# A change to a kernel

A Trainium2 kernel in Tile for eight cores. Each change is traced through the code before it is run; then its result is given, and at the end why.

## The inputs

From the reference program:

~~~python
D_MODEL = 1024
BATCH = 1
SEQ = 1024
DEPTH = 1
N_META = 16
CHUNK = 128
HGRN_HEADS = 4
HGRN_HEAD_DIM = 128
HGRN_WIDTH = HGRN_HEADS * HGRN_HEAD_DIM
CONV_GROUPS = 4
CONV_WIDTH_CH = 512
CONV_K = 3
MIX_WIDTH = HGRN_WIDTH + CONV_WIDTH_CH
IN_PROJ_WIDTH = 4 * HGRN_WIDTH + 3 * CONV_WIDTH_CH
N_EXPERTS = 64
TOP_K = 8
EXPERT_FF = 256
SHARED_FF = 256
ROUTED_SCALE = 2.5
EXPERT_BLOCK = 128
EPS = 1e-6
kernel_name = 'hymba_hgrn2_shortconv_moe'
_drawn_inputs = setup_float32
def setup_float32(seed: int = 0) -> dict:
    key = jax.random.key(0)
    ks = jax.random.split(key, 20)
    nrm = jax.random.normal
    return {
        'x': nrm(ks[0], (BATCH, SEQ, D_MODEL), jnp.float32),
        'meta_tokens': nrm(ks[1], (N_META, D_MODEL), jnp.float32),
        'norm_mix_g': 1.0 + 0.02 * nrm(ks[2], (DEPTH, D_MODEL), jnp.float32),
        'w_in': nrm(ks[3], (DEPTH, D_MODEL, IN_PROJ_WIDTH), jnp.float32) * D_MODEL ** -0.5,
        'lb_table': 0.5 * nrm(ks[4], (DEPTH + 1, HGRN_WIDTH), jnp.float32),
        'hgrn_norm_g': 1.0 + 0.02 * nrm(ks[5], (DEPTH, HGRN_WIDTH), jnp.float32),
        'conv_w': nrm(ks[6], (DEPTH, CONV_K, CONV_WIDTH_CH), jnp.float32) * CONV_K ** -0.5,
        'conv_norm_g': 1.0 + 0.02 * nrm(ks[7], (DEPTH, CONV_WIDTH_CH), jnp.float32),
        'w_out': nrm(ks[8], (DEPTH, MIX_WIDTH, D_MODEL), jnp.float32) * MIX_WIDTH ** -0.5,
        'norm_ffn_g': 1.0 + 0.02 * nrm(ks[9], (DEPTH, D_MODEL), jnp.float32),
        'w_router': nrm(ks[10], (DEPTH, D_MODEL, N_EXPERTS), jnp.float32) * D_MODEL ** -0.5,
        'router_bias': 0.01 * nrm(ks[11], (DEPTH, N_EXPERTS), jnp.float32),
        'w_gate_e': nrm(ks[12], (DEPTH, N_EXPERTS, D_MODEL, EXPERT_FF), jnp.float32) * D_MODEL ** -0.5,
        'w_up_e': nrm(ks[13], (DEPTH, N_EXPERTS, D_MODEL, EXPERT_FF), jnp.float32) * D_MODEL ** -0.5,
        'w_down_e': nrm(ks[14], (DEPTH, N_EXPERTS, EXPERT_FF, D_MODEL), jnp.float32) * EXPERT_FF ** -0.5,
        'w_gate_s': nrm(ks[15], (DEPTH, D_MODEL, SHARED_FF), jnp.float32) * D_MODEL ** -0.5,
        'w_up_s': nrm(ks[16], (DEPTH, D_MODEL, SHARED_FF), jnp.float32) * D_MODEL ** -0.5,
        'w_down_s': nrm(ks[17], (DEPTH, SHARED_FF, D_MODEL), jnp.float32) * SHARED_FF ** -0.5,
        'norm_final_g': 1.0 + 0.02 * nrm(ks[18], (D_MODEL,), jnp.float32),
    }
def setup_float32(seed=0):
    import zlib
    import numpy as np
    out = dict(_drawn_inputs(seed))
    spreads = {}
    factors = {}
    for name, (base, spread) in spreads.items():
        noise = np.random.default_rng([zlib.crc32(name.encode()), seed]).standard_normal(out[name].shape)
        drawn = base * np.exp(spread * noise) if base else spread * noise
        out[name] = __import__('jax').numpy.asarray(drawn.astype(out[name].dtype))
    for name, factor in factors.items():
        out[name] = (out[name] * factor).astype(out[name].dtype)
    return out
def setup_inputs():
    return {k: jnp.asarray(v).astype(jnp.bfloat16) for k, v in setup_float32(0).items()}
~~~

## The kernel

This version passes the check below. Parts that the changes do not touch are left out, as marked.

~~~python
import numpy as np
import concourse.bass as bass
from concourse.libnrt import PhysicalAddress, get_dma_mask_from_physical, logical_to_physical_core_id
from concourse import mybir
from concourse.kernels.custom_comms.mesh import (
    tile_mesh_allgather_device,
    tile_mesh_alltoall_device,
    tile_mesh_reducescatter_device,
)
F32 = mybir.dt.float32
F16 = mybir.dt.float16
BF16 = mybir.dt.bfloat16
U8 = mybir.dt.uint8
U16 = mybir.dt.uint16
U32 = mybir.dt.uint32
I32 = mybir.dt.int32
ACT = mybir.ActivationFunctionType
ALU = mybir.AluOpType
PSUM = bass.MemoryType.PSUM
GROUPS = [list(range(8))]
ALLAX = ("core_a", "core_b", "hbm")
HEADAX = ("core_b", "hbm")
EPS = 1e-6
H = 16
NT = 512
T = H + NT
TOK = 1024
CAP = 192
NCH = CAP // 16
NP = 2
TP = 128 // NP
CP = 1024 // NP
BLK = ((0, 128), (128, CAP - 128))
def input_shard_spec():
    return {
        "w_gate_e": (None, ALLAX, None, None),
        "w_up_e": (None, ALLAX, None, None),
        "w_down_e": (None, ALLAX, None, None),
        "lb_table": (None, HEADAX),
        "hgrn_norm_g": (None, HEADAX),
        "conv_norm_g": (None, HEADAX),
        "conv_w": (None, None, HEADAX),
    }
def _pack(parts, dt):
    off, n, cols = {}, 0, []
    for k, a in parts:
        a = a.reshape(128, -1).astype(dt)
        off[k] = (n, n + a.shape[1])
        n += a.shape[1]
        cols.append(a)
    return np.ascontiguousarray(np.concatenate(cols, 1)), off
def _consts16():
    p = np.arange(128)
    return _pack(
        [
            ("tri", p[:, None] < p[None, :]),
            ("ones", np.ones((128, 128))),
            ("r16", p[:, None] // 8 == p[None, :] % 16),
            ("emask", p[:, None] % 8 == np.arange(8)[None, :]),
            ("tok8", np.repeat(8 * (np.arange(8)[None, :] * 128 + p[:, None] + 1), 8, 1)),
            ("iota16", np.tile(np.repeat(np.arange(16), 8), (128, 8))),
            ("zsel", (np.arange(240)[None, :] == 112 + p[:, None] % 16)),
            ("iotac", np.tile(np.repeat(np.arange(NCH) - 256, 64), (128, 1))),
        ],
        np.float16,
    )
def _consts32():
    p = np.arange(128)
    c = np.arange(NCH)
    return _pack(
        [
            ("psum2", (p[:, None] % TP == p[None, :] % TP)),
            ("cmask", (c[None, :] % 8) == p[:, None] // 16),
            ("dump", np.stack([1025 + p, 1025 + 128 + p % 64], 1)),
        ],
        np.float32,
    )
def kernel(tc, ins, outs):
# ... lines 79 to 93 left out
    part_d = nc.dram_tensor("part_rows", [TOK + CAP, 1024], BF16)
    rows_d = nc.dram_tensor("xn_rows", [TOK, 1024], F16)
    halo_d = nc.dram_tensor("halo_rows", [32, 1024], BF16)
# ... lines 97 to 104 left out
    def after(ins, *deps):
        for d in deps:
            tc.add_manual_dep(
                ins.ins,
                d.ins.name,
                mybir.DependencyInfo(mybir.DependencyClass.Sync, mybir.DependencyReason.DATA),
                reason="pacing",
            )
        return ins
    with ExitStack() as st:
        P = st.enter_context(tc.tile_pool(name="const", bufs=1))
        W = st.enter_context(tc.tile_pool(name="wts", bufs=1))
        MX = ExitStack()
        M = MX.enter_context(tc.tile_pool(name="mix", bufs=1))
        MS = MX.enter_context(tc.tile_pool(name="mixs", bufs=2))
        LD = ExitStack()
# ... lines 121 to 125 left out
        ident = P.tile([128, 128], F16, name="ident")
# ... lines 127 to 129 left out
        for i in range(4):
            t = M.tile([128, 1024], BF16, name=f"xt{i}")
            nc.sync.dma_start(out=t[:], in_=x[bass.ds(s_half * 512 + i * 128, 128), :])
            xt.append(t)
        win = M.tile([128, 8, 7, 128], BF16, name="win")
        win_d = ins["w_in"][0].rearrange("(k p) (g h c) -> p k g h c", p=128, g=7, h=4)
        def load_win(g):
            nc.sync.dma_start(
                out=win[:, :, g, :],
                in_=win_d[:, :, g, bass.ds(s_head, 1), :].rearrange("p k o c -> p k (o c)"),
            )
        load_win(1)
        xh = M.tile([16, 1024], BF16, name="xh")
        nc.sync.dma_start(out=xh[:], in_=halo_d[bass.ds(s_half * 16, 16), :])
        halfm = P.tile([128, 1], F32, name="halfm")
        nc.sync.dma_start(out=halfm[:], in_=half_d[bass.ds(sp, 1)].rearrange("o p c -> (o p) c"))
        vecs = P.tile([32, 128], BF16, name="vecs")
# ... lines 147 to 154 left out
        mask = P.tile([128, 128], U8, name="mask")
        nc.sync.dma_start(out=mask[:], in_=mask_d[:, :])
        xown = P.tile([128, 1024], BF16, name="xown")
        nc.sync.dma_start(out=xown[:], in_=x[bass.ds(sp * 128, 128), :])
        wout = M.tile([128, 8, 1024], BF16, name="wout")
        nc.sync.dma_start(out=wout[:], in_=ins["w_out"][0].rearrange("(k p) n -> p k n", p=128))
        wr = W.tile([128, 8, 64], BF16, name="wr")
        nc.sync.dma_start(out=wr[:], in_=ins["w_router"][0].rearrange("(k p) n -> p k n", p=128))
        gffn = P.tile([128, 1024], BF16, name="gffn")
        nc.sync.dma_start(out=gffn[:], in_=ins["norm_ffn_g"][0:1, :].to_broadcast([128, 1024]))
        rbias = P.tile([128, 64], BF16, name="rbias")
        nc.sync.dma_start(out=rbias[:], in_=ins["router_bias"][0:1, :].to_broadcast([128, 64]))
        k16 = P.tile([128, c16.shape[1]], F16, name="k16")
        nc.sync.dma_start(out=k16[:], in_=c16_d[:, :])
        k32 = P.tile([128, c32.shape[1]], F32, name="k32")
        nc.sync.dma_start(out=k32[:], in_=c32_d[:, :])
        LD.close()
        wgs = W.tile([128, 8, 256], BF16, name="wgs")
        wus = W.tile([128, 8, 256], BF16, name="wus")
        wds = W.tile([128, 2, 1024], BF16, name="wds")
        gfin = P.tile([128, CP], BF16, name="gfin")
        def load_shared(*deps):
            for t, n in ((wgs, "w_gate_s"), (wus, "w_up_s"), (wds, "w_down_s")):
                after(nc.sync.dma_start(out=t[:], in_=ins[n][0].rearrange("(k p) n -> p k n", p=128)), *deps)
        def load_gfin(*deps):
            for c in range(NP):
                after(
                    nc.sync.dma_start(
                        out=gfin[c * TP : (c + 1) * TP, :],
                        in_=ins["norm_final_g"][c * CP : (c + 1) * CP]
                        .rearrange("(o n) -> o n", o=1)
                        .to_broadcast([TP, CP]),
                    ),
                    *deps,
                )
        def zero_rows(p0, p1, *deps):
            zb = z16[:].bitcast(BF16)
            for lo, hi in ((0, TOK // 2), (TOK // 2, TOK), (TOK, TOK + 128))[p0:p1]:
                after(
                    nc.sync.dma_start(
                        out=part_d[lo:hi, :].rearrange("(p r) (h c) -> p (r h) c", p=128, h=2),
                        in_=zb.unsqueeze(1).to_broadcast([128, (hi - lo) // 64, 512]),
                    ),
                    *deps,
                )
            if p1 < 4:
                return
            after(
                nc.sync.dma_start(
                    out=part_d[TOK + 128 :, :].rearrange("p (h c) -> p h c", h=2),
                    in_=zb[0 : CAP - 128].unsqueeze(1).to_broadcast([CAP - 128, 2, 512]),
                ),
                *deps,
            )
        wge, wue, wde = {}, {}, {}
        def load_expert(pool, e, parts, *deps):
            for dst, nm, n in ((wge, "wge", "w_gate_e"), (wue, "wue", "w_up_e"), (wde, "wde", "w_down_e")):
                if nm[1] not in parts:
                    continue
                t = pool.tile([128, 2, 1024] if nm == "wde" else [128, 8, 256], BF16, name=f"{nm}{e}")
                d = nc.sync.dma_start(out=t[:], in_=ins[n][0, e].rearrange("(k p) n -> p k n", p=128))
                after(d, *deps)
                dst[e] = t
        def C16(k):
            return k16[:, o16[k][0] : o16[k][1]]
        def C32(k):
            return k32[:, o32[k][0] : o32[k][1]]
        onesb = P.tile([128, 128], BF16, name="onesb")
        nc.gpsimd.memset(onesb[:], 1.0)
        one1 = P.tile([128, 1], F32, name="one1")
        nc.gpsimd.memset(one1[:], 1.0)
        epst = P.tile([128, 1], F32, name="epst")
        nc.gpsimd.memset(epst[:], EPS)
        z16 = P.tile([128, 512], F16, name="z16")
        nc.gpsimd.memset(z16[:], 0.0)
        h1 = P.tile([128, 1024], F32, name="h1")
        xT2 = P.tile([128, 8, 128], F16, name="xT2")
        xrow = P.tile([128, 1024], F16, name="xrow")
        gates = P.tile([128, 64], F16, name="gates")
        vT = P.tile([128, 32], F32, name="vT")
        gR = P.tile([128, 8, 8], F16, name="gR")
        def rstd_of(ss, n, dst):
            nc.scalar.activation(dst, ss, ACT.Ln, scale=1.0 / n, bias=epst[0 : dst.shape[0], :])
            nc.scalar.activation(dst, dst, ACT.Exp, scale=-0.5)
        with MX:
            xT = M.tile([128, 8, T], F16, name="xT")
            with tc.tile_pool(name="psM", bufs=1, space=PSUM) as ps, tc.manual_schedule(
                engines={mybir.EngineType.PE, mybir.EngineType.Activation, mybir.EngineType.DVE}
            ):
                SPL = ((0, 256), (256, T))
                def warm(n):
                    wps = ps.tile([128, 512], F32, name="b6")
                    for _ in range(n):
                        nc.tensor.matmul(wps[:], lhsT=z16[:, 0:128], rhs=z16[:], start=True, stop=True)
                warm(14)
                hm1 = M.tile([128, 1], F32, name="hm1")
                identb = M.tile([32, 32], BF16, name="identb")
                nc.vector.tensor_copy(identb[:], ident[0:32, 0:32])
                xns = {}
                def norm(i):
                    src = xh if i == 0 else xt[i - 1]
                    n = 16 if i == 0 else 128
                    ss = MS.tile([128, 1], F32, name="ss", bufs=4)
                    sq = MS.tile([128, 1024], BF16, name="sq", bufs=1)
                    nc.scalar.activation(sq[0:n, :], src[0:n, :], ACT.Square, accum_out=ss[0:n, :])
                    rs = MS.tile([128, 1], F32, name="rs", bufs=4)
                    rstd_of(ss[0:n, :], 1024, rs[0:n, :])
                    xns[i] = (src, n, rs)
                def scale(i):
                    src, n, rs = xns[i]
                    xn = MS.tile([128, 1024], F16, name="xn", bufs=3)
                    nc.vector.tensor_scalar_mul(xn[0:n, :], src[0:n, :], rs[0:n, :])
                    xns[i] = (xn, n)
                def trans(i, bank):
                    xn, n = xns[i]
                    pt = ps.tile([128, 8, 128], F16, name=bank)
                    for k in range(8):
                        nc.tensor.transpose(pt[:, k, 0:n], xn[0:n, k * 128 : (k + 1) * 128], ident[0:n, 0:n])
                    xns[i] = (pt, n)
                def evac(i):
                    pt, n = xns[i]
                    c0 = NT if i == 0 else (i - 1) * 128
                    nc.vector.tensor_tensor(
                        xT[:, :, c0 : c0 + n],
                        pt[:, :, 0:n],
                        vT[:, 0:8].unsqueeze(2).to_broadcast([128, 8, n]),
                        op=ALU.mult,
                    )
                pjt = {}
                def proj_half(g, j):
                    if j == 0:
                        pjt[g] = ps.tile([128, 2, 512], F32, name="pp", bufs=2)
                    a0, a1 = SPL[j]
                    for k in range(8):
                        nc.tensor.matmul(
                            pjt[g][:, j, 0 : a1 - a0],
                            lhsT=win[:, k, g, :],
                            rhs=xT[:, k, a0:a1],
                            start=(k == 0),
                            stop=(k == 7),
                        )
# ... lines 296 to 299 left out
                pv = ps.tile([128, 32], BF16, name="b5")
# ... lines 301 to 320 left out
                lb = M.tile([128, 4], F32, name="lb")
# ... lines 322 to 329 left out
                def proj(g):
                    proj_half(g, 0)
                    proj_half(g, 1)
                    return pjt[g]
                def tokens(t, g, fn):
                    for j, (a0, a1) in enumerate(((0, 256), (256, NT))):
                        fn(t[:, a0:a1], pjt[g][:, j, 0:256])
                ez = M.tile([128, T], F32, name="ez")
                lf = M.tile([128, T], F32, name="lf")
                kk = M.tile([128, T], F32, name="kk")
                b = M.tile([128, 1 + NT], F32, name="b")
                bh = M.tile([128, H], F32, name="bh")
                nc.gpsimd.memset(b[:, 0:1], 0.0)
                def decays(j):
                    a0, a1 = SPL[j]
                    nc.scalar.activation(ez[:, a0:a1], pjt[1][:, j, 0 : a1 - a0], ACT.Exp, scale=-1.0)
                    nc.scalar.activation(ez[:, a0:a1], ez[:, a0:a1], ACT.Ln, bias=one1[:])
                    nc.scalar.activation(ez[:, a0:a1], ez[:, a0:a1], ACT.Exp, scale=-1.0)
                    nc.scalar.activation(lf[:, a0:a1], ez[:, a0:a1], ACT.Ln, scale=omlb, bias=lbf)
                def keys(j):
                    a0, a1 = SPL[j]
                    nc.vector.tensor_tensor_scan(
                        b[:, 1 + a0 : 1 + min(a1, NT)],
                        one1[:, 0:1].to_broadcast([128, min(a1, NT) - a0]),
                        lf[:, a0 : min(a1, NT)],
                        0.0 if j == 0 else b[:, a0 : a0 + 1],
                        op0=ALU.mult,
                        op1=ALU.add,
                    )
                    nc.vector.tensor_scalar(kk[:, a0:a1], ez[:, a0:a1], nomlb, omlb, op0=ALU.mult, op1=ALU.add)
# ... lines 360 to 364 left out
                pvt = ps.tile([128, 4, 128], F32, name="b5")
# ... lines 366 to 374 left out
                pvh = ps.tile([16, 128], F32, name="b6")
# ... lines 376 to 388 left out
                q = M.tile([128, NT], F32, name="q")
                tokens(q, 0, lambda o, i_: nc.scalar.copy(o, i_))
                qx = q[:]
                vv = M.tile([128, 4, 128], F16, name="vv")
                nc.scalar.copy(vv[:], pvt[:])
                vh = M.tile([16, 128], F16, name="vh")
                nc.scalar.copy(vh[:], pvh[:])
                proj(5)
                ed = M.tile([128, T], F32, name="ed")
# ... lines 398 to 405 left out
                LV = (64, 32, 16)
                lev = {}
                for L in LV:
# ... lines 409 to 411 left out
                    ek = M.tile([128, nb, L], F32, name=f"ek{L}")
                    eq = M.tile([128, nb, L], F32, name=f"eq{L}")
                    nc.gpsimd.tensor_tensor(eq[:], bv[:, :, 1, :], ref, op=ALU.subtract)
                    lev[L] = (ek, eq, nb, bv, ref)
                def lev_sub(L):
                    ek, eq, nb, bv, ref = lev[L]
                    nc.vector.tensor_tensor(ek[:], ref, bv[:, :, 0, :], op=ALU.subtract)
                def lev_exp(L):
                    ek, eq, nb, bv, ref = lev[L]
                    nc.scalar.activation(ek[:], ek[:], ACT.Exp)
                    nc.scalar.activation(eq[:], eq[:], ACT.Exp)
                def lev_mul(L):
                    ek, eq, nb, bv, ref = lev[L]
                    kv = kx.rearrange("p (n a l) -> p n a l", a=2, l=L)
                    qv = qx.rearrange("p (n a l) -> p n a l", a=2, l=L)
                    kt_ = M.tile([128, nb, L], F16, name=f"kt{L}")
                    qt_ = M.tile([128, nb, L], F16, name=f"qt{L}")
                    g_k = nc.vector.tensor_mul(kt_[:], ek[:], kv[:, :, 0, :])
                    nc.gpsimd.tensor_mul(qt_[:], eq[:], qv[:, :, 1, :])
                    if L == 16:
                        zero_rows(0, 4, g_k)
                        load_expert(W, 0, "gu", g_k)
                    return kt_, qt_
                dcc = M.tile([128, 2, 4], F32, name="dcc")
# ... lines 436 to 438 left out
                kh = M.tile([128, T], F16, name="kh")
                nc.vector.tensor_mul(kh[:], ed[:], kk[:])
                nc.scalar.activation(dcc[:], dcc[:], ACT.Exp)
                pkt = ps.tile([128, 5, 128], F16, name="b6")
# ... lines 443 to 447 left out
                khT = M.tile([128, 5, 128], F16, name="khT")
                nc.vector.tensor_copy(khT[:, 0:4, :], pkt[:, 0:4, :])
                nc.vector.tensor_copy(khT[0:16, 4, :], pkt[0:16, 4, :])
                u = M.tile([128, 2 + NT], F32, name="u")
# ... lines 452 to 457 left out
                ekd = M.tile([128, 32, 16], F32, name="ekd")
                eqd = M.tile([128, 32, 16], F32, name="eqd")
                nc.vector.tensor_tensor(ekd[:], ref, bv, op=ALU.subtract)
                pdS = ps.tile([128, 4, 128], F32, name="b5")
                pdh = ps.tile([128, 128], F32, name="b7")
# ... lines 463 to 466 left out
                S = M.tile([128, 5, 128], F32, name="S")
                S16 = M.tile([128, 128], F16, name="S16")
# ... lines 469 to 478 left out
                stR = M.tile([128, 8, 128], F16, name="stR")
# ... lines 480 to 484 left out
                qe = M.tile([128, 4, 128], F32, name="qe")
# ... lines 486 to 491 left out
                pA = ps.tile([128, 4, 128], F32, name="b8")
# ... lines 493 to 514 left out
                qh = M.tile([128, 4, 128], F16, name="qh")
                nc.gpsimd.tensor_mul(qh[:], qe[:], qx.rearrange("p (c t) -> p c t", c=4))
                yc = M.tile([128, NT], F32, name="yc")
                nc.scalar.mul(yc[:], u[:, 0:NT], vT[:, 20:21])
                pD = ps.tile([128, 4, 128], F32, name="b7")
# ... lines 520 to 523 left out
                Sc = M.tile([128, 4, 128], F16, name="Sc")
# ... lines 525 to 534 left out
                def groupnorm(pss, src, n, dst):
                    sq = MS.tile([128, NT], BF16, name="gsq")
                    nc.scalar.activation(sq[:], src, ACT.Square)
                    nc.tensor.matmul(pss[:], lhsT=onesb[:], rhs=sq[:], start=True, stop=True)
                    nc.scalar.activation(dst, pss[:], ACT.Ln, scale=1.0 / n, bias=epst[:])
                    nc.scalar.activation(dst, dst, ACT.Exp, scale=-0.5)
                pcn = ps.tile([128, NT], F32, name="b6")
                rc = M.tile([128, NT], F32, name="rc")
                groupnorm(pcn, yc[:], 128, rc[:])
                eg = M.tile([128, NT], F32, name="eg")
# ... lines 545 to 547 left out
                Sin = M.tile([128, 128], F32, name="Sin")
# ... lines 549 to 551 left out
                Sall = M.tile([128, 4, 128], F16, name="Sall")
# ... lines 553 to 556 left out
                pO = ps.tile([128, 4, 128], F32, name="b5")
# ... lines 558 to 562 left out
                ro = M.tile([128, NT], F32, name="ro")
                pcn2 = ps.tile([128, NT], F32, name="b8")
                groupnorm(pcn2, pOf, 128, ro[:])
                yS = M.tile([128, 8, 2, 128], F16, name="yS")
# ... lines 567 to 580 left out
                oe = M.tile([128, NT], F32, name="oe")
# ... lines 582 to 594 left out
                yR = M.tile([128, 8, 256], F16, name="yR")
# ... lines 596 to 598 left out
            yL = M.tile([128, 4, 2, 128], F16, name="yL")
# ... lines 600 to 602 left out
            with tc.tile_pool(name="psD", bufs=1, space=PSUM) as psD:
                po = psD.tile([128, 2, 512], F32, name="po")
                ss2 = M.tile([128, 2], F32, name="ss2")
                sq = M.tile([128, 1024], BF16, name="sq2")
# ... lines 607 to 620 left out
                ss = MS.tile([128, 1], F32, name="ssx")
                nc.vector.tensor_add(ss[:], ss2[:, 0:1], ss2[:, 1:2])
                rs = MS.tile([128, 1], F32, name="rsx")
                rstd_of(ss[:], 1024, rs[:])
                pt = psD.tile([128, 8, 128], F16, name="pt")
# ... lines 626 to 633 left out
                pl = psD.tile([128, 64], F32, name="pl")
                for k in range(8):
                    nc.tensor.matmul(pl[:], lhsT=xT2[:, k, :], rhs=wr[:, k, :], start=(k == 0), stop=(k == 7))
                sc = M.tile([128, 64], F32, name="sc")
# ... lines 638 to 640 left out
                sb = M.tile([128, 64], F32, name="sb")
                nc.vector.tensor_add(sb[:], sc[:], rbias[:])
                t8 = M.tile([128, 8], F32, name="t8")
                nc.vector.max(t8[:], sb[:])
                rp = M.tile([128, 64], F32, name="rp")
                nc.vector.match_replace(rp[:], t8[:], sb[:], -1e30)
                mk = M.tile([128, 64], F32, name="mk")
                nc.vector.tensor_tensor(mk[:], rp[:], sb[:], op=ALU.is_lt)
                gsum = M.tile([128, 1], F32, name="gsum")
# ... lines 650 to 654 left out
        with tc.tile_pool(name="moe", bufs=1) as Q, tc.tile_pool(name="moes", bufs=2) as QS:
            with tc.collective(replica_groups=GROUPS, shared_outs=[gR[:], rows_d[:, :]], sems=2) as cc:
# ... lines 657 to 664 left out
                )
                cc.wait_inc(cc.sems[0], i0, acquire=[gR[:]])
                cc.wait_inc(cc.sems[1], i1, acquire=[rows_d[:, :]])
            tc.keep_in_program_order(nc.scalar.preload_act_table_set("silu_and_others"))
            rowi = Q.tile([128, 2, 8], U32, name="rowi")
            rowg = Q.tile([128, 2, 8], U32, name="rowg")
            RW = Q.tile([128, 2, 2, 8], F32, name="RW")
            with tc.tile_pool(name="psI", bufs=1, space=PSUM) as psI:
                ps = psI.tile([128, 4, 128], F32, name="pgu0")
# ... lines 674 to 683 left out
                sl = Q.tile([128, 2, 128], F32, name="sl")
                nc.scalar.activation(sl[:], ps[:, 0:2, :], ACT.Silu)
                hs = Q.tile([128, 2, 128], BF16, name="hs")
                nc.vector.tensor_tensor(hs[:], sl[:], ps[:, 2:4, :], op=ALU.mult)
                pd = psI.tile([128, 2, 512], F32, name="pds")
# ... lines 689 to 698 left out
                Ms = Q.tile([128, 8, 8], F16, name="Ms")
# ... lines 700 to 702 left out
                xrt = [
                    [Q.tile([128, 1024], F16, name=f"xr{b_}_{i}") for b_ in range(2)] for i in range(3)
                ]
                hbuf = [Q.tile([128, 2, 256], BF16, name=f"h_{i}") for i in range(2)]
# ... lines 707 to 710 left out
                pp = psI.tile([128, 8, 8], F32, name="pp")
# ... lines 712 to 720 left out
                pn = psI.tile([1, 8, 8], F32, name="pn")
                nc.tensor.matmul(pn[:], lhsT=C16("ones")[:, 0:1], rhs=Ms[:], start=True, stop=True)
                pos = Q.tile([128, 64], I32, name="pos")
# ... lines 724 to 731 left out
                jp = Q.tile([128, 64], I32, name="jp")
                nc.vector.tensor_scalar(jp[:], pos[:], 15, None, op0=ALU.bitwise_and)
                jc = Q.tile([128, 64], I32, name="jc")
                nc.vector.tensor_scalar(jc[:], pos[:], 4, None, op0=ALU.arith_shift_right)
                j16 = Q.tile([128, 2, 64], F16, name="j16")
                nc.vector.tensor_copy(j16[:, 0, :], jp[:])
                nc.vector.tensor_copy(j16[:, 1, :], jc[:])
                def tab(k, n):
                    return C16(k).rearrange("p (i q) -> p i q", i=n)
                A = Q.tile([128, 8, 16, 8], F16, name="A")
# ... lines 742 to 747 left out
                B0 = Q.tile([128, NCH, 64], F16, name="B0")
# ... lines 749 to 751 left out
                B = Q.tile([128, 2, NCH, 64], F16, name="B")
# ... lines 753 to 761 left out
                pD = psI.tile([128, 2, NCH, 8], F32, name="pDi")
# ... lines 763 to 770 left out
                Dm = Q.tile([128, 2, NCH, 8], F16, name="Dm")
# ... lines 772 to 777 left out
                pL = psI.tile([128, 2, NCH, 8], F32, name="pL")
                g_pl = nc.tensor.matmul(pL[:], lhsT=C16("r16"), rhs=Dm[:], start=True, stop=True)
                wps = psI.tile([128, 512], F32, name="wps")
                for _ in range(11):
                    after(nc.tensor.matmul(wps[:], lhsT=z16[:, 0:128], rhs=z16[:], start=True, stop=True), g_pl)
                LM = Q.tile([128, 2, 8, NCH], F32, name="LM")
# ... lines 784 to 791 left out
                t3 = Q.tile([128, 2, 8], F32, name="t3")
                nc.vector.tensor_scalar(t3[:], RW[:, 0], 0.125, -1.0, op0=ALU.mult, op1=ALU.add)
                g_rw = nc.vector.tensor_scalar_max(rowg[:], t3[:], 0.0)
                t2 = Q.tile([128, 2, 8], F32, name="t2")
# ... lines 796 to 803 left out
                g_li = nc.vector.tensor_tensor(rowi[:], t3[:], t2[:], op=ALU.add)
                g_h1 = after(
                    nc.vector.tensor_tensor(h1[:], h1[:], pds[:].rearrange("p a b -> p (a b)"), op=ALU.add), g_li
                )
                hsp = Q.tile([128, 2, 1024], BF16, name="hsp")
                after(nc.gpsimd.tensor_copy(hsp[:, 0], h1[:]), g_h1)
                nc.gpsimd.tensor_sub(hsp[:, 1], h1[:], hsp[:, 0])
                zselb = Q.tile([128, 240], BF16, name="zselb")
                after(nc.gpsimd.tensor_copy(zselb[:], C16("zsel")), g_h1)
                identb2 = Q.tile([128, 128], BF16, name="identb2")
                after(nc.gpsimd.tensor_copy(identb2[:], ident[:]), g_h1)
                load_expert(W, 3, "ud", g_h1)
                load_gfin(g_h1)
                cnt = Q.tile([1, 8], F32, name="cnt")
                nc.vector.reduce_sum(cnt[:], pn[:].rearrange("p t e -> p e t"), axis=mybir.AxisListType.X)
                cmx = Q.tile([1, 1], F32, name="cmx")
                nc.vector.reduce_max(cmx[:], cnt[:], axis=mybir.AxisListType.X)
                over = Q.tile([1, 1], I32, name="over")
                nc.vector.tensor_scalar(over[:], cmx[:], float(CAP), None, op0=ALU.is_gt)
            with tc.tile_pool(name="psE", bufs=1, space=PSUM) as psE:
# ... lines 824 to 827 left out
                def gather(e):
                    xr[e] = []
                    for b_, (r0, n) in enumerate(BLK):
                        g = xrt[e % 3][b_]
                        nc.gpsimd.indirect_dma_start(
                            out=g[0:n, :],
                            out_offset=None,
                            in_=rows_d[:, :],
                            in_offset=bass.IndirectOffsetOnAxis(ap=rowg[0:n, b_, e : e + 1], axis=0),
                            compute_op=ALU.bypass,
                        )
                        xr[e].append(g)
                def transp(e):
                    g = QS.tile([128, 8, CAP], F16, name="xg")
                    for h in range(2):
                        pt = psE.tile([128, 4, 2, 128], F16, name=f"pt{h}")
# ... lines 844 to 858 left out
                def gate_up(e):
                    pg = psE.tile([128, 2, CAP], F32, name="pg")
                    pu = psE.tile([128, 2, CAP], F32, name="pu")
# ... lines 862 to 871 left out
                    s_ = QS.tile([128, 2, CAP], F32, name="s_")
# ... lines 873 to 878 left out
                def down(e):
                    for b_, (r0, n) in enumerate(BLK):
                        pd = psF.tile([128, 2, 512], F32, name=f"pd{b_}")
                        for j in range(2):
                            for f in range(2):
                                nc.tensor.matmul(
                                    pd[:, j, :],
                                    lhsT=hx[e][:, f, r0 : r0 + 128],
                                    rhs=wde[e][:, f, j * 512 : (j + 1) * 512],
                                    start=(f == 0),
                                    stop=(f == 1),
                                )
                        ye = QS.tile([128, 1024], BF16, name=f"ye{b_}")
                        g_ = RW[0:n, 1, b_, e : e + 1]
                        if b_ == 0:
                            nc.vector.tensor_scalar_mul(ye[0:n, :], pd[0:n].rearrange("p a b -> p (a b)"), g_)
                        else:
                            nc.scalar.mul(ye[0:n, :], pd[0:n].rearrange("p a b -> p (a b)"), g_)
                        sc_ = nc.gpsimd.indirect_dma_start(
                            out=part_d[:, :],
                            out_offset=bass.IndirectOffsetOnAxis(ap=rowi[0:n, b_, e : e + 1], axis=0),
                            in_=ye[0:n, :],
                            in_offset=None,
                            compute_op=ALU.add,
                        )
                        if b_ == 1:
                            tc.declare_no_dep(sc_.ins, first.ins, reason="the two row blocks of an expert are disjoint")
                        else:
                            first = sc_
                def overflow():
                    gO = Q.tile([128, 8, 8], F32, name="gO")
# ... lines 910 to 917 left out
                    fx = Q.tile([128, 8, 2, 512], F16, name="aR")
                    for tt in range(8):
                        rt = Q.tile([128, 2, 1024], F16, name="sqf")
                        nc.sync.dma_start(out=rt[:, 0, :], in_=rows_d[tt * 128 : tt * 128 + 128, :])
                        for h in range(2):
                            pt = psE.tile([128, 4, 2, 128], F16, name=f"pt{h}")
# ... lines 924 to 932 left out
                    for hf in range(2):
                        acc = [
                            Q.tile([128, 1024], F32, name=n_) for n_ in ("wge5", "wue5", "wde5", "wge6")
# ... lines 936 to 938 left out
                        for e in range(8):
# ... lines 940 to 944 left out
                            ):
                                t = Q.tile([128, i_, 2048 // i_], BF16, name=n_)
# ... lines 947 to 950 left out
                            pf = [psE.tile([128, 2, 512], F32, name=f"pd{i_}") for i_ in range(2)]
# ... lines 952 to 961 left out
                            s_ = Q.tile([128, 2, 512], F32, name="wue6")
                            nc.scalar.activation(s_[:], pf[0][:], ACT.Silu)
                            h_ = Q.tile([128, 2, 512], BF16, name="of")
                            nc.vector.tensor_tensor(h_[:], s_[:], pf[1][:], op=ALU.mult)
                            for i_ in range(4):
                                for j in range(2):
                                    po = psE.tile([128, 512], F32, name=f"pt{j}")
                                    for f in range(2):
# ... lines 970 to 975 left out
                                        )
                                    aj = acc[i_][:, j * 512 : (j + 1) * 512]
                                    nc.vector.scalar_tensor_tensor(
                                        aj, po[:], gO[:, hf * 4 + i_, e : e + 1], aj, op0=ALU.mult, op1=ALU.add
                                    )
                        for i_ in range(4):
                            ob = Q.tile([128, 2, 1024], BF16, name="sqf")
                            nc.vector.tensor_copy(ob[:, 0, :], acc[i_][:])
                            r0 = hf * 512 + i_ * 128
                            nc.sync.dma_start(out=part_d[r0 : r0 + 128, :], in_=ob[:, 0, :])
                for e in range(3):
                    gather(e)
# ... lines 988 to 1003 left out
                for e in range(8):
# ... lines 1005 to 1011 left out
                    if e == 5:
                        oA = [Q.tile([128, 4, CP], BF16, name=n_) for n_ in ("wge4", "wue4", "wde4", "wge5")]
                        for t in oA:
                            nc.vector.memset(t[:], 0.0)
            aR = Q.tile([128, NP, 8 // NP, 1024], BF16, name="aR")
            part_q = part_d[0:TOK, :].rearrange("(s q g p) c -> q s g p c", s=8, q=NP, p=16)
            with tc.collective(replica_groups=GROUPS, shared_outs=[aR[:]], sems=NP) as cc:
                incs = [
                    cc.remote_dma_broadcast_einops(
# ... lines 1021 to 1027 left out
                for q in range(NP):
                    cc.wait_inc(cc.sems[q], incs[q], acquire=[aR[:, q]])
            tc.keep_in_program_order(nc.scalar.preload_act_table_set("natural_log_exp_and_others"))
            ofs = []
            with tc.tile_pool(name="psG", bufs=1, space=PSUM) as psG, tc.manual_schedule(
                engines={mybir.EngineType.PE, mybir.EngineType.DVE, mybir.EngineType.Activation}
            ):
                wp = psG.tile([128, 512], F32, name="wp")
                pr = [psG.tile([128, CP], F32, name=f"pr{q}") for q in range(NP)]
                pq = [psG.tile([128, 1], F32, name=f"pq{q}") for q in range(NP)]
                def warm2(n):
                    for _ in range(n):
                        nc.tensor.matmul(wp[:], lhsT=z16[:, 0:128], rhs=z16[:], start=True, stop=True)
                for q in range(NP):
                    nc.tensor.matmul(pr[q][:], lhsT=z16[:, 0:128], rhs=z16[:, 0:CP], start=True, stop=False)
                    for c in range(NP):
                        for i_ in range(2):
                            nc.tensor.matmul(
                                pr[q][c * TP : (c + 1) * TP, :],
                                lhsT=identb2[:, q * TP : (q + 1) * TP],
                                rhs=hsp[:, i_, c * CP : (c + 1) * CP],
                                start=False,
                                stop=False,
                            )
                warm2(24)
                for q in range(NP):
                    n_g = 8 // NP
                    for c in range(NP):
                        for g in range(n_g):
                            m0 = 112 - c * TP - 16 * g
                            nc.tensor.matmul(
                                pr[q][:],
                                lhsT=zselb[:, m0 : m0 + 128],
                                rhs=aR[:, q, g, c * CP : (c + 1) * CP],
                                start=False,
                                stop=(c == NP - 1 and g == n_g - 1),
                            )
                    sq = Q.tile([128, CP], BF16, name=f"sqq{q}")
                    ss = Q.tile([128, 1], F32, name=f"ssq{q}")
                    nc.scalar.activation(sq[:], pr[q][:], ACT.Square, accum_out=ss[:])
                    hg = Q.tile([128, CP], F32, name=f"hg{q}")
                    nc.vector.tensor_mul(hg[:], pr[q][:], gfin[:])
                    nc.tensor.matmul(pq[q][:], lhsT=C32("psum2"), rhs=ss[:], start=True, stop=True)
                    rs = Q.tile([128, 1], F32, name=f"rsq{q}")
                    rstd_of(pq[q][:], 1024, rs[:])
                    of = Q.tile([128, CP], BF16, name=f"of{q}")
                    nc.vector.tensor_scalar_mul(of[:, 0 : CP // 2], hg[:, 0 : CP // 2], rs[:])
                    nc.scalar.mul(of[:, CP // 2 :], hg[:, CP // 2 :], rs[:])
                    ofs.append(of)
            with tc.collective(replica_groups=GROUPS, shared_outs=[t[:] for t in oA], sems=NP) as cc:
                for arm in tc.SwitchCoreId([mybir.EngineType.Pool]):
                    rank = arm.logical % 8
                    first = arm.logical - rank
                    def phys(r):
                        return logical_to_physical_core_id(first + r, arm.node_id_4, trn_type="TRN2")
                    dst = PhysicalAddress.from_phys(phys(0))
                    for q in range(NP):
                        cc.remote_dma(
                            oA[2 * q + rank // 4][:, rank % 4, :],
# ... lines 1087 to 1089 left out
                            routing_id=dst.rid,
                            dma_engine_mask=get_dma_mask_from_physical(phys(rank), phys(0)),
                        )
                    if rank == 0:
                        for q in range(NP):
                            cc.wait_inc(
                                cc.sems[q],
                                sum(get_dma_mask_from_physical(phys(r), phys(0)).bit_count() for r in range(8)),
                                acquire=[t[:] for t in oA[2 * q : 2 * q + 2]],
                            )
            out_v = out[0].rearrange("(r q t) (g c) -> q g t r c", r=8, q=NP, g=NP)
            for q in range(NP):
                for i in range(2):
                    for c in range(NP):
                        nc.sync.dma_start(
                            out=out_v[q, c][:, 4 * i : 4 * i + 4, :],
                            in_=oA[2 * q + i][c * TP : (c + 1) * TP],
                        )
~~~

## The check

Each version is built for the chip and then run in the instruction-level simulator with its race detector on. The run must end, and the outputs must be finite and agree with the reference within bounds. A version can fail by a data race, a semaphore race, a deadlock, NaN or inf, wrong values, a read of memory that it has not written, or a refusal by the build. The simulator fills memory that was never written with NaN and refuses most reads of bytes that still belong to an earlier tile. Tile gives a tile its slot at its first write; tiles of one tag take their slots in the order in which the code first writes them, while other ready work may be reordered; a deadlock over slots is found when the kernel is built.

## Change 1, to the kernel above

~~~diff
--- before.py
+++ after.py
@@ -27,9 +27,10 @@
 TOK = 1024
 CAP = 192
 NCH = CAP // 16
-NP = 2
+NP = 4
 TP = 128 // NP
 CP = 1024 // NP
+ZS = NP * 16 * (8 // NP - 1) + NP - 1
 BLK = ((0, 128), (128, CAP - 128))
 def input_shard_spec():
     return {
@@ -59,7 +60,12 @@
             ("emask", p[:, None] % 8 == np.arange(8)[None, :]),
             ("tok8", np.repeat(8 * (np.arange(8)[None, :] * 128 + p[:, None] + 1), 8, 1)),
             ("iota16", np.tile(np.repeat(np.arange(16), 8), (128, 8))),
-            ("zsel", (np.arange(240)[None, :] == 112 + p[:, None] % 16)),
+            ("zsel", np.arange(128 + ZS)[None, :] == ZS + NP * (p[:, None] % 16)),
+            (
+                "isel",
+                (np.arange(127 + NP)[None, None, :] == NP - 1 + NP * (p[:, None, None] % TP))
+                & (p[:, None, None] // TP == np.arange(NP)[None, :, None]),
+            ),
             ("iotac", np.tile(np.repeat(np.arange(NCH) - 256, 64), (128, 1))),
         ],
         np.float16,
@@ -69,7 +75,7 @@
     c = np.arange(NCH)
     return _pack(
         [
-            ("psum2", (p[:, None] % TP == p[None, :] % TP)),
+            ("psum2", (p[:, None] // NP == p[None, :] // NP)),
             ("cmask", (c[None, :] % 8) == p[:, None] // 16),
             ("dump", np.stack([1025 + p, 1025 + 128 + p % 64], 1)),
         ],
@@ -177,16 +183,15 @@
             for t, n in ((wgs, "w_gate_s"), (wus, "w_up_s"), (wds, "w_down_s")):
                 after(nc.sync.dma_start(out=t[:], in_=ins[n][0].rearrange("(k p) n -> p k n", p=128)), *deps)
         def load_gfin(*deps):
-            for c in range(NP):
-                after(
-                    nc.sync.dma_start(
-                        out=gfin[c * TP : (c + 1) * TP, :],
-                        in_=ins["norm_final_g"][c * CP : (c + 1) * CP]
-                        .rearrange("(o n) -> o n", o=1)
-                        .to_broadcast([TP, CP]),
-                    ),
-                    *deps,
-                )
+            after(
+                nc.sync.dma_start(
+                    out=gfin[:].rearrange("(t g) c -> t g c", g=NP),
+                    in_=ins["norm_final_g"]
+                    .rearrange("(o g c) -> o g c", o=1, g=NP)
+                    .to_broadcast([TP, NP, CP]),
+                ),
+                *deps,
+            )
         def zero_rows(p0, p1, *deps):
             zb = z16[:].bitcast(BF16)
             for lo, hi in ((0, TOK // 2), (TOK // 2, TOK), (TOK, TOK + 128))[p0:p1]:
@@ -805,13 +810,6 @@
                 g_h1 = after(
                     nc.vector.tensor_tensor(h1[:], h1[:], pds[:].rearrange("p a b -> p (a b)"), op=ALU.add), g_li
                 )
-                hsp = Q.tile([128, 2, 1024], BF16, name="hsp")
-                after(nc.gpsimd.tensor_copy(hsp[:, 0], h1[:]), g_h1)
-                nc.gpsimd.tensor_sub(hsp[:, 1], h1[:], hsp[:, 0])
-                zselb = Q.tile([128, 240], BF16, name="zselb")
-                after(nc.gpsimd.tensor_copy(zselb[:], C16("zsel")), g_h1)
-                identb2 = Q.tile([128, 128], BF16, name="identb2")
-                after(nc.gpsimd.tensor_copy(identb2[:], ident[:]), g_h1)
                 load_expert(W, 3, "ud", g_h1)
                 load_gfin(g_h1)
                 cnt = Q.tile([1, 8], F32, name="cnt")
@@ -917,7 +915,7 @@
                     )
                     fx = Q.tile([128, 8, 2, 512], F16, name="aR")
                     for tt in range(8):
-                        rt = Q.tile([128, 2, 1024], F16, name="sqf")
+                        rt = Q.tile([128, 2, 1024], F16, name="hsp")
                         nc.sync.dma_start(out=rt[:, 0, :], in_=rows_d[tt * 128 : tt * 128 + 128, :])
                         for h in range(2):
                             pt = psE.tile([128, 4, 2, 128], F16, name=f"pt{h}")
@@ -961,7 +959,7 @@
                                         )
                             s_ = Q.tile([128, 2, 512], F32, name="wue6")
                             nc.scalar.activation(s_[:], pf[0][:], ACT.Silu)
-                            h_ = Q.tile([128, 2, 512], BF16, name="of")
+                            h_ = Q.tile([128, 2, 512], BF16, name="wde6")
                             nc.vector.tensor_tensor(h_[:], s_[:], pf[1][:], op=ALU.mult)
                             for i_ in range(4):
                                 for j in range(2):
@@ -979,7 +977,7 @@
                                         aj, po[:], gO[:, hf * 4 + i_, e : e + 1], aj, op0=ALU.mult, op1=ALU.add
                                     )
                         for i_ in range(4):
-                            ob = Q.tile([128, 2, 1024], BF16, name="sqf")
+                            ob = Q.tile([128, 2, 1024], BF16, name="hsp")
                             nc.vector.tensor_copy(ob[:, 0, :], acc[i_][:])
                             r0 = hf * 512 + i_ * 128
                             nc.sync.dma_start(out=part_d[r0 : r0 + 128, :], in_=ob[:, 0, :])
@@ -1009,8 +1007,16 @@
                     down(e)
                     if e + 3 < 8:
                         gather(e + 3)
+                    if e == 2:
+                        hsp = Q.tile([128, 2, 1024], BF16, name="hsp")
+                        nc.vector.tensor_copy(hsp[:, 0], h1[:])
+                        nc.vector.tensor_sub(hsp[:, 1], h1[:], hsp[:, 0])
+                        zselb = Q.tile([128, 128 + ZS], BF16, name="zselb")
+                        nc.vector.tensor_copy(zselb[:], C16("zsel"))
+                        iselb = Q.tile([128, NP, 127 + NP], BF16, name="iselb")
+                        nc.vector.tensor_copy(iselb[:].rearrange("p a b -> p (a b)"), C16("isel"))
                     if e == 5:
-                        oA = [Q.tile([128, 4, CP], BF16, name=n_) for n_ in ("wge4", "wue4", "wde4", "wge5")]
+                        oA = [Q.tile([128, 8, CP], BF16, name=n_) for n_ in ("wge4", "wue4", "wde4", "wge5")]
                         for t in oA:
                             nc.vector.memset(t[:], 0.0)
             aR = Q.tile([128, NP, 8 // NP, 1024], BF16, name="aR")
@@ -1034,19 +1040,18 @@
             ):
                 wp = psG.tile([128, 512], F32, name="wp")
                 pr = [psG.tile([128, CP], F32, name=f"pr{q}") for q in range(NP)]
-                pq = [psG.tile([128, 1], F32, name=f"pq{q}") for q in range(NP)]
+                pqt = psG.tile([128, NP], F32, name="pq")
                 def warm2(n):
                     for _ in range(n):
                         nc.tensor.matmul(wp[:], lhsT=z16[:, 0:128], rhs=z16[:], start=True, stop=True)
                 for q in range(NP):
-                    nc.tensor.matmul(pr[q][:], lhsT=z16[:, 0:128], rhs=z16[:, 0:CP], start=True, stop=False)
                     for c in range(NP):
                         for i_ in range(2):
                             nc.tensor.matmul(
-                                pr[q][c * TP : (c + 1) * TP, :],
-                                lhsT=identb2[:, q * TP : (q + 1) * TP],
+                                pr[q][:],
+                                lhsT=iselb[:, q, NP - 1 - c : NP - 1 - c + 128],
                                 rhs=hsp[:, i_, c * CP : (c + 1) * CP],
-                                start=False,
+                                start=(c == 0 and i_ == 0),
                                 stop=False,
                             )
                 warm2(24)
@@ -1054,7 +1059,7 @@
                     n_g = 8 // NP
                     for c in range(NP):
                         for g in range(n_g):
-                            m0 = 112 - c * TP - 16 * g
+                            m0 = ZS - c - NP * 16 * g
                             nc.tensor.matmul(
                                 pr[q][:],
                                 lhsT=zselb[:, m0 : m0 + 128],
@@ -1067,9 +1072,9 @@
                     nc.scalar.activation(sq[:], pr[q][:], ACT.Square, accum_out=ss[:])
                     hg = Q.tile([128, CP], F32, name=f"hg{q}")
                     nc.vector.tensor_mul(hg[:], pr[q][:], gfin[:])
-                    nc.tensor.matmul(pq[q][:], lhsT=C32("psum2"), rhs=ss[:], start=True, stop=True)
+                    nc.tensor.matmul(pqt[:, q : q + 1], lhsT=C32("psum2"), rhs=ss[:], start=True, stop=True)
                     rs = Q.tile([128, 1], F32, name=f"rsq{q}")
-                    rstd_of(pq[q][:], 1024, rs[:])
+                    rstd_of(pqt[:, q : q + 1], 1024, rs[:])
                     of = Q.tile([128, CP], BF16, name=f"of{q}")
                     nc.vector.tensor_scalar_mul(of[:, 0 : CP // 2], hg[:, 0 : CP // 2], rs[:])
                     nc.scalar.mul(of[:, CP // 2 :], hg[:, CP // 2 :], rs[:])
@@ -1083,7 +1088,7 @@
                     dst = PhysicalAddress.from_phys(phys(0))
                     for q in range(NP):
                         cc.remote_dma(
-                            oA[2 * q + rank // 4][:, rank % 4, :],
+                            oA[q][:, rank, :],
                             ofs[q][:],
                             remote_sem=cc.sems[q],
                             pid=dst.pnc,
@@ -1095,13 +1100,8 @@
                             cc.wait_inc(
                                 cc.sems[q],
                                 sum(get_dma_mask_from_physical(phys(r), phys(0)).bit_count() for r in range(8)),
-                                acquire=[t[:] for t in oA[2 * q : 2 * q + 2]],
+                                acquire=[oA[q][:]],
                             )
-            out_v = out[0].rearrange("(r q t) (g c) -> q g t r c", r=8, q=NP, g=NP)
+            out_v = out[0].rearrange("(r q t) (g c) -> q (t g) r c", r=8, q=NP, g=NP)
             for q in range(NP):
-                for i in range(2):
-                    for c in range(NP):
-                        nc.sync.dma_start(
-                            out=out_v[q, c][:, 4 * i : 4 * i + 4, :],
-                            in_=oA[2 * q + i][c * TP : (c + 1) * TP],
-                        )
+                nc.sync.dma_start(out=out_v[q], in_=oA[q][:])
~~~

### Trace

1. The hunks in order.
 - `NP = 4` gives TP = 32 and CP = 256; `ZS` = 4·16·1 + 3 = 67.
 - `zsel` is rebuilt with 195 columns, and `isel` is new with 4·131 = 524 columns. Both are in `k16`.
 - `psum2` now groups rows by `p // NP`.
 - `load_gfin` becomes one DMA into `gfin[:].rearrange("(t g) c -> t g c", g=NP)`.
 - The GpSimd builds of `hsp`, `zselb` and `identb2` are removed.
 - In `overflow`, tag `sqf` becomes `hsp` (twice) and `of` becomes `wde6`.
 - At `e == 2`, DVE builds `hsp`, `zselb` and `iselb`; `oA` tiles become [128, 8, 256].
 - `pqt` is one [128, 4] PSUM tile. The z16 seed matmul goes and `iselb` matmuls write all of `pr[q]`.
 - `m0` changes, `pqt` columns replace `pq[q]`, `remote_dma` targets `oA[q][:, rank, :]`, and output is one DMA per q.

2. `zsel`: column 67 + 4(p%16) is set. With `m0 = ZS - c - NP*16*g`, the column hit in the slice is m = c + 64g + 4(p%16).
 - First trip c=0, g=0: m0 = 67, and the slice ends at 195, the exact width.
 - Middle trip c=2, g=0: m0 = 65.
 - Last trip c=3, g=1: m0 = 0.
 - With t = 16g + p%16, m = 4t + c, and t covers 0..31.
 No index leaves the table.

3. `isel`: the broadcast shapes are (128,1,131) and (128,4,1), so the array is (128,4,131) and `_pack` flattens it to 524. The slice starts at 3−c, so 3−c+m = 3+4(p%32) gives m = 4(p%32)+c. For c=0 the slice is 3:131, for c=3 it is 0:128. Rows p//32 == q select the tokens of block q. This is the same 4t+c layout as step 2. The slice starts at odd bf16 elements; the Trainium skill's SBUF page asks only for a multiple of the element size, which holds.

4. Does dropping the z16 matmul leave part of `pr[q]` without a first write? The first `iselb` matmul has `start=(c == 0 and i_ == 0)` and covers all 128 partitions and 256 columns, writing zeros where nothing is selected. The rest accumulate, ending with `stop` at c=3, g=1. One group owns each bank, so no other start clears its bits. That closes it.

5. PSUM banks of psG: `wp` takes 2 KiB, one bank; `pr0..3` take 1 KiB each, padded to a bank; `pqt` takes one. Total 6 of 8. Four separate `pq` tiles would have made 9, so the merge is needed.

6. Can `pqt` columns clash? Matmul q=1 writes column 1 of the bank that ACT reads for column 0. Its rhs `ss` for q=1 comes from `nc.scalar.activation(sq[:], pr[q][:], ACT.Square, ...)`, which in the manual ACT order follows the Ln and Exp of q=0. So column 0 has been read before the PE write, and Tile's bank tracking serialises the pair besides. The start clears bits, not data, and each column is its own complete group.

7. `psum2` with p//4 sums rows 4t..4t+3, the four column blocks of token t, and `rstd_of(..., 1024, ...)` divides by the full width. That agrees with the layout.

8. Does moving `hsp` to `e == 2` leave a reader without data? `h1` is final at `g_h1`. `hsp[:, 0]` precedes `tensor_sub` in data order, and all readers are in psG afterwards. The three tiles are bf16 in SBUF, legal for DVE, and the 0/1 tables are exact in bf16.

9. Tag `hsp` is shared with `rt` and `ob`, both 4096 bytes. If `overflow()` were called after e=2, `rt` would wait on `hsp`, which is live until psG. The call is left out. However, `acc` uses tag `wge5`, and `oA` holds `wge5` from `e == 5` to the end, so in the passing version the call precedes that point. The diff context shows the tail of the loop body without the call, so lines 988-1003 are the likely place, although lines 1005-1008 are hidden too. `h_` on `wde6` needs 2048 of 4096 bytes. Whether the hidden weight names include `wde6` is not visible and is not guessed at.

10. Space: `k16` grows by 479·2 = 958 bytes and `gfin` shrinks by 512. In the moe pool, `sqf` (4096) and `of` (2048) disappear, while `identb2` (256) becomes `iselb` (1048). `oA` stays at 4096 each, `aR` at 16384. Growth in the const pool is about 450 bytes, and the total cannot be formed.

11. Output: `"(r q t) (g c) -> q (t g) r c"` has t stepping 1024 and g stepping 256, so (t g) is one dim of 128 with step 256. Row 4t+g of `oA[q]` therefore lands at token t, columns 256g on. Partition is dim 0 on the SBUF side, step one row. `remote_dma` fills slot `rank` 0..7, and the wait on `cc.sems[q]` acquires `oA[q][:]`, read by that q's DMA. Correct.

12. `load_gfin`: row 4t+g must hold `norm_final_g[256g : 256g+256]`.
 - The destination `gfin[:].rearrange("(t g) c -> t g c", g=NP)` has dims [4 rows, 32], [1 row, 4], [1, 256].
 - The source is [0, 32], [256, 4], [1, 256]. Its step-0 and step-256 dims cannot be folded into one, so the pair (t g) cannot be taken as one partition dim on both sides.
 Is a second dim that steps a whole partition addressed as meant? The Trainium skill's DMA page names this case: an SBUF-side access pattern whose non-leading dim steps whole partitions builds and runs, but the DGE takes the partition from dim 0 alone and applies later steps inside that partition's row. The exemption for a destination walked through a shape register does not fit, as no such register appears in the printed lines.

13. By that rule, for t=0 the run g=0 lands in partition 0 of `gfin`. Runs g=1, 2, 3 land 512, 1024 and 1536 bytes further in partition 0, past the 512-byte row, in whatever is allocated there. For t=1 it is partition 4, and for t=31 partition 124. Partitions 4t+1, 4t+2 and 4t+3 of `gfin` get nothing.

14. Does anything else write those partitions? `load_gfin(g_h1)` is the only writer printed. The removed code wrote `gfin[c * TP : (c + 1) * TP, :]` per block, partition in dim 0. The first reader is `nc.vector.tensor_mul(hg[:], pr[q][:], gfin[:])` at q=0, over all 128 partitions. Ninety-six of them would be unwritten.

15. Weighing: the selection tables, PSUM grouping, `pqt`, tags and output mapping hold in the printed lines. The `gfin` destination is the one access against a stated rule, and if it is applied as stated it fails on every schedule. The first symptom would be the read of never-written `gfin` rows, with NaN behind it. What remains open is whether an access pattern read flat would place the rows as intended, in which case the version should pass. Forecast: a read of unwritten memory at the `gfin` multiply, held with moderate confidence.

Verdict before the run: it reads memory that it has not written, or goes out of bounds (chance of passing: 46 in 100).

### Result

The version read memory that it had not written, or went out of bounds.

~~~text
concourse.bass_interp.WorkerFailure: Worker process crashed during simulation: 1 (exit code 1), 2 (exit code 1), 3 (exit code 1), 4 (exit code 1), 5 (exit code 1), 6 (exit code 1), 7 (exit code 1), 8 (exit code 1)
Worker 1 raised ValueError: gfin_164: access pattern [[1024, 32], [1, 1024]] at element offset 0, with 2-byte elements, spans bytes [0, 2048) of each partition, counted from the tensor's first byte there, but the tensor's bytes there are [0, 512). On trn2 a run past the end does not wrap into the next partition: it lands on whatever is allocated after the tensor in the same one. Keep the access inside the tensor, or allocate one tensor that covers the whole range
(The other workers' errors are in this exception's `raised`, and on stderr.)
~~~

## Trying a fix

Steps 12 and 13 of the trace already found this fault. The message's `gfin_164` is the `load_gfin` destination: its g and c dims (4 and 256) fold to [1, 1024], 2048 bytes from each fourth partition, against a 512-byte row. The repair fills every row through partition dim 0.

~~~diff
--- before.py
+++ after.py
@@ -184,13 +184,12 @@
                 after(nc.sync.dma_start(out=t[:], in_=ins[n][0].rearrange("(k p) n -> p k n", p=128)), *deps)
         def load_gfin(*deps):
-            after(
-                nc.sync.dma_start(
-                    out=gfin[:].rearrange("(t g) c -> t g c", g=NP),
-                    in_=ins["norm_final_g"]
-                    .rearrange("(o g c) -> o g c", o=1, g=NP)
-                    .to_broadcast([TP, NP, CP]),
-                ),
-                *deps,
-            )
+            for t in range(TP):
+                after(
+                    nc.sync.dma_start(
+                        out=gfin[t * NP : (t + 1) * NP, :],
+                        in_=ins["norm_final_g"].rearrange("(g c) -> g c", g=NP),
+                    ),
+                    *deps,
+                )
         def zero_rows(p0, p1, *deps):
             zb = z16[:].bitcast(BF16)
~~~

Thirty-two DMAs of four consecutive partitions each write all 128 rows once, and row 4t+g receives norm_final_g[256g : 256g+256]. No access leaves the 512-byte row. SBUF space is unchanged; the new cost is 31 more DMAs. The rest of the change may still hide a fault, in the tail's values or the collective, since the run stopped at this load. The trace's arithmetic for those parts holds, so a pass is likelier. Chance of passing: 82 in 100.

The patched version passed the check.

The run confirms that four-row loads through dim 0 close the refusal and that the rest of the change then agrees with the reference in the simulator; it was not run on a chip. The patch cures the fault: every row of `gfin` is now written once, inside its own bytes. It gives up the one-DMA form of `load_gfin` for 32 small loads. No other hunk was tested alone.

## Why change 1 failed

Only dim 0 of an SBUF-side DMA access pattern selects partitions; every later dim runs on inside that partition's row. A destination walked through a DGE shape register is exempt, and step 12 found none in the printed lines. The rule stands in the message and in the Trainium skill's DMA page.

Before the change, each DMA wrote `gfin[c * TP : (c + 1) * TP, :]`, a block of consecutive rows through dim 0, so no later dim stepped a partition.

A run on a chip would go wrong: by the message, the bytes past the end land on whatever is allocated after the tensor in the same partition. Three of every four `gfin` rows would also stay unwritten (not run).

The trace in hindsight. The verdict named the right class of failure, and steps 12 and 13 decided it.

Step 15 is false in its "The first symptom would be the read of never-written `gfin` rows, with NaN behind it". The first symptom was the refusal of the DMA's own pattern; the multiply was not reached. The forecast at the end of that step, which places the failure at the `gfin` multiply, is false for the same reason.

The result settles step 15's open doubt about a flat reading: the pattern is not taken so. Step 9 rested on left-out lines for where `overflow()` is called; the patched version, which differs from the failing one only in `load_gfin`, supports its close for this check.

To carry over. When a change folds several DMAs into one by rearranging an SBUF tile's rows into two dims, write out the [step, count] pairs and check that every dim after the first stays inside one partition's row, unless the destination is walked through a DGE shape register.
